# A change to a kernel

A Trainium2 kernel in raw Bass. Each change is traced through the code before it is run; then its result is given, and at the end why.

## The inputs

From the reference program:

~~~python
D_MODEL = 1024
BATCH = 1
SEQ = 256
DEPTH = 1
DEC_BATCH = 1
DEC_SEQ = 1024
PAST_LEN = 512
GRID_W = 64
EPS = 1e-6
H_A = 8
DK = 128
DV = 128
CONV_W = 5
CHUNK = 64
S5_W = 1024
S5_P = 16
S5_G = S5_W // S5_P
S5_N = 64
D_FF = -(-8 * D_MODEL // (3 * 256)) * 256
QKV_DIM = 2 * H_A * DK + H_A * DV
Z_DIM = H_A * DV
IN_DIM = QKV_DIM + Z_DIM + 4 * H_A + S5_W + 2 * D_MODEL
kernel_name = 'bidir_deltanet_s5_prefix_dit_step'
~~~

The reference program's inputs, by name, type and shape:

~~~text
x_prompt: float32 [1, 256, 1024]
x_sample: float32 [1, 1024, 1024]
c: float32 [1, 1024]
state_delta: float32 [1, 1, 2, 8, 128, 128]
state_s5_re: float32 [1, 1, 2, 64, 64]
state_s5_im: float32 [1, 1, 2, 64, 64]
c_ctx: float32 [1024]
w_ada: float32 [1, 1024, 6144]
b_ada: float32 [1, 6144]
norm1: float32 [1, 1024]
w_in: float32 [1, 1024, 7200]
conv_w: float32 [1, 5, 3072]
a_log: float32 [1, 2, 8]
dt_bias: float32 [1, 2, 8]
dn_norm: float32 [1, 128]
w_br_a: float32 [1, 1024, 1024]
s5_a_re: float32 [1, 2, 64, 64]
s5_a_im: float32 [1, 2, 64, 64]
s5_log_dt: float32 [1, 2, 64]
s5_b_re: float32 [1, 2, 64, 64, 16]
s5_b_im: float32 [1, 2, 64, 64, 16]
s5_c_re: float32 [1, 2, 64, 16, 64]
s5_c_im: float32 [1, 2, 64, 16, 64]
s5_d: float32 [1, 64, 16]
w_glu: float32 [1, 1024, 1024]
b_glu: float32 [1, 1024]
w_br_b: float32 [1, 1024, 1024]
w_out: float32 [1, 1024, 1024]
norm2: float32 [1, 1024]
w_gu: float32 [1, 1024, 5632]
w_down: float32 [1, 2816, 1024]
norm_f: float32 [1024]
~~~

## The kernel

This version passes the check below. Parts that the changes do not touch are left out, as marked.

~~~python
from contextlib import ExitStack
import numpy as np
import concourse.bass as bass
from concourse import mybir
F32 = mybir.dt.float32
BF16 = mybir.dt.bfloat16
ALU = mybir.AluOpType
ACT = mybir.ActivationFunctionType
P = 128
D = 1024
KT = D // P
NS, NP_ = 1024, 256
T = NS + NP_
# ... lines 14 to 17 left out
H = 8
# ... lines 19 to 21 left out
NB = NB_S + NB_P
# ... lines 23 to 33 left out
PADW = T + 2 * CONV_W - 2
# ... lines 35 to 47 left out
def constants():
# ... lines 49 to 61 left out
    m = np.ones((2 * 32, T), np.float32)
# ... lines 63 to 66 left out
def setup(nc, ins, outs, consts, ctx):
    K = Names()
    K.nc, K.i, K.o, K.c = nc, ins, outs, consts
    def sb(name, shape, dt=F32, stack=ctx):
        return stack.enter_context(nc.sbuf_tensor(name, list(shape), dt))
    def ps(name, shape, stack):
        return stack.enter_context(nc.psum_tensor(name, list(shape), F32))
    K.phase_sems = []
    def sem(name):
        K.phase_sems.append(nc.alloc_semaphore(name=name))
        return K.phase_sems[-1]
    K.sb, K.ps, K.sem = sb, ps, sem
    K.hn = sb("hn", [P, 2, KT, T], BF16)
    K.w_raw = sb("w_raw", [P, 2, KT, P])
    K.w_pair = sb("w_pair", [P, 2, 2, KT, P], BF16)
    K.ident = sb("ident", [P, P])
    K.ones = sb("ones", [P, P])
    K.eps = sb("eps", [P, 1])
    K.mod = sb("mod", [P, 6 * KT, 2])
    K.vec = sb("vec", [P, 7 * KT + 1])
    K.conv_w = sb("conv_w_t", [P, CONV_W * 3 * H])
    K.norm_g = [K.vec[:, j * KT:(j + 1) * KT] for j in (2, 3, 4)]
    K.b_glu = K.vec[:, 5 * KT:6 * KT]
    K.s5_d = K.vec[:, 6 * KT:7 * KT]
    K.dn_norm = K.vec[:, 7 * KT:7 * KT + 1]
    K.mul1 = sb("mul1", [P, KT, 2])
    K.mul2 = sb("mul2", [P, KT, 2])
    K.w_loaded = [sem("w_loaded_0"), sem("w_loaded_1")]
    K.w_high = sem("w_high")
    K.w_low = sem("w_low")
    K.tile_done = sem("tile_done")
    K.tile_read = [sem("tile_read_0"), sem("tile_read_1")]
    K.ada_in = [sem(f"ada_in_{i}") for i in range(ADA_SLOTS)]
    K.ada_used = sem("ada_used")
    K.ada_sum = sem("ada_sum")
    K.ada_turned = sem("ada_turned")
    K.ada_done = sem("ada_done")
    K.x_spilled = sem("x_spilled")
    K.pulse = sem("pulse")
    K.scratch_x = nc.dram_tensor("scratch_x", [P, KT, T], F32, kind="Internal").ap()
    K.scratch_o = nc.dram_tensor("scratch_o", [H, P, 2, T], BF16, kind="Internal").ap()
    K.scratch_cum = nc.dram_tensor("scratch_cum", [64, T], F32, kind="Internal").ap()
    K.scratch_u = nc.dram_tensor("scratch_u", [KT, P, L5, NC5], F32, kind="Internal").ap()
    K.scratch_g = nc.dram_tensor("scratch_g", [3 * KT, P, T], F32, kind="Internal").ap()
    K.scratch_y = nc.dram_tensor("scratch_y", [KT, P, L5, NC5], F32, kind="Internal").ap()
    K.q = 0
# ... lines 113 to 118 left out
def load_tile(K, sync, q, slot, src, kt=KT):
    sync.wait_ge(K.w_low, 2 * q + slot + 1)
    sync.sem_inc(K.pulse, 1)
    sync.dma_start(K.w_raw[:, slot, 0:kt, :], src.rearrange("(k p) c -> p k c", p=P)).then_inc(K.w_loaded[slot], 16)
def split_high(K, act, q, slot, kt=KT):
    act.wait_ge(K.w_loaded[slot], (q + 1) * 16)
    act.wait_ge(K.tile_done, 2 * q + slot + 1)
    act.activation(K.w_pair[:, slot, 0, 0:kt, :], K.w_raw[:, slot, 0:kt, :], ACT.Copy).then_inc(K.w_high, 1)
def split_low(K, pool, q, slot, kt=KT):
    pool.wait_ge(K.w_high, 2 * q + slot + 1)
    pool.tensor_tensor(K.w_pair[:, slot, 1, 0:kt, :], K.w_raw[:, slot, 0:kt, :], K.w_pair[:, slot, 0, 0:kt, :],
                       ALU.subtract).then_inc(K.w_low, 1)
PASSES = ((0, 0), (0, 1), (1, 0))
def multiply_part(K, pe, slot, out, x, first, n, kt=KT):
    for i in range(first, first + n):
        k, (w, a), (c0, cn) = i // 9, PASSES[i // 3 % 3], CHUNKS[i % 3]
        mm = pe.matmul(out[:, c0:c0 + cn], K.w_pair[:, slot, w, k, :], x[:, a, k, c0:c0 + cn],
                       start=i < 3, stop=i >= 9 * kt - 3)
    if first + n == 9 * kt:
        mm.then_inc(K.tile_done, 1)
def multiply_tile(K, pe, q, slot, out, x, kt=KT):
    pe.wait_ge(K.w_low, 2 * q + slot + 3)
    pe.wait_ge(K.tile_read[slot], q + 1)
    multiply_part(K, pe, slot, out, x, 0, 9 * kt, kt)
def wait_tile(K, eng, q, slot):
    eng.wait_ge(K.tile_done, 2 * q + slot + 3)
def sources(K):
    w = {n: K.i[n][0] for n in ("w_in", "w_br_a", "w_glu", "w_br_b", "w_out")}
    cols = lambda a, j, step, c0: a[:, bass.ds(j * step + c0, P)]
    src = {
        "u": (lambda j, slot: cols(w["w_in"], j, 2 * P, U0 + slot * P), KT),
        "gates": (lambda j, slot: cols(w["w_in"], j, P, (GB0 if slot else GA0) + GATE_J0 * P), KT),
        "branch_a": (lambda j, slot: cols(w["w_br_a"], j, 2 * P, slot * P), KT),
        "glu": (lambda j, slot: cols(w["w_glu"], j, 2 * P, slot * P), KT),
# ... lines 153 to 160 left out
def load_pair(K, sync, q, name, j):
    src, kt = sources(K)[name]
    for slot in range(2):
        load_tile(K, sync, q, slot, src(j, slot), kt)
def low_pair(K, pool, q, name):
    kt = sources(K)[name][1]
    for slot in range(2):
        split_low(K, pool, q, slot, kt)
def stream(K, block, loops, following, before=None):
    order = [n for n, _, _ in loops[1:]] + [following]
    @block.sync
    def _(sync):
        if before:
            before(sync)
        for (name, n, q), after in zip(loops, order):
            with sync.Fori(1, n) as j:
                load_pair(K, sync, q + j, name, j)
            if after:
                load_pair(K, sync, q + n, after, 0)
    @block.gpsimd
    def _(pool):
        for (name, n, q), after in zip(loops, order):
# ... lines 183 to 218 left out
def phase_input(K, x, st):
    nc = K.nc
    with st:
# ... lines 222 to 227 left out
        rstd = K.sb("n1_rstd", [P, T], stack=st)
        tn = K.sb("n1_t", [P, KT, T], stack=st)
# ... lines 230 to 239 left out
        NT = T // P
# ... lines 241 to 244 left out
        with nc.Block() as block:
# ... lines 246 to 267 left out
            def _(pool):
# ... lines 269 to 277 left out
                for s, n in ((K.w_low, 2), (K.tile_done, 2), (K.tile_read[0], 1), (K.tile_read[1], 1)):
                    pool.sem_inc(s, n)
                for t in range(3, NT):
                    pool.wait_ge(s_tr, 2 * (t - 2))
                    load_x(t)
                pool.wait_ge(s_trr, 2 * NT)
                pool.wait_ge(K.ada_used, KT)
                pool.dma_start(K.scratch_x, x[:, :, :]).then_inc(K.x_spilled, 16)
                for k in range(1, KT, 2):
                    pool.wait_ge(s_hi, k + 1)
                    pool.tensor_tensor(K.hn[:, 1, k, :], tn[:, k, :], K.hn[:, 0, k, :], ALU.subtract).then_inc(s_lp, 1)
                pool.wait_ge(s_lp, KT // 2)
            @block.tensor
            def _(pe):
# ... lines 292 to 302 left out
                for t in range(NT):
# ... lines 304 to 324 left out
            def _(act):
# ... lines 326 to 343 left out
                for k in range(KT):
# ... lines 345 to 350 left out
                    act.activation(K.hn[:, 0, k, :], tn[:, k, :], ACT.Copy).then_inc(s_hi, 1)
            @block.vector
            def _(dve):
# ... lines 354 to 361 left out
                for t in range(NT):
# ... lines 363 to 389 left out
                def low(k):
                    dve.wait_ge(s_hi, k + 1)
                    dve.tensor_tensor(K.hn[:, 1, k, :], tn[:, k, :], K.hn[:, 0, k, :], ALU.subtract).then_inc(s_ld, 1)
# ... lines 393 to 401 left out
def rstd_stages(K, st, x, name):
    sq = K.sb(name + "_sq", [P, 2, T], stack=st)
    ss = K.ps(name + "_ss", [P, 1536], st)
    rstd = K.sb(name + "_rstd", [P, T], stack=st)
    s_sq, s_k, s_r = K.sem(name + "_squared"), K.sem(name + "_summed"), K.sem(name + "_rstd_done")
    def act_part(act):
# ... lines 408 to 412 left out
        act.activation(rstd[:, :], ss[:, 0:T], ACT.Ln, scale=1.0 / D, bias=K.eps[:, :])
# ... lines 414 to 422 left out
def norm_modulate(K, st, x, mul, shift, name):
    t = K.sb(name + "_t", [P, 2, T], stack=st)
    act_part, pe_part, rstd, s_r = rstd_stages(K, st, x, name)
    s_t, s_h, s_hi, s_lo = (K.sem(name + n) for n in ("_scaled", "_hn", "_high", "_low"))
    with K.nc.Block() as block:
        @block.scalar
        def _(act):
            act_part(act)
            for k in range(KT):
# ... lines 432 to 437 left out
                act.activation(K.hn[:, 0, k, :], t[:, k % 2, :], ACT.Copy).then_inc(s_hi, 1)
# ... lines 439 to 442 left out
        def _(dve):
            def low(k):
                dve.wait_ge(s_hi, k + 1)
                dve.tensor_tensor(K.hn[:, 1, k, :], t[:, k % 2, :], K.hn[:, 0, k, :], ALU.subtract).then_inc(s_lo, 1)
# ... lines 447 to 455 left out
    K.beta = K.sb("beta", [P, 2, H, NB], stack=outer)
    K.cum = K.sb("cum", [P, 2, H, NB], stack=outer)
    K.gamma = K.sb("gamma", [P, 2, H, NB], stack=outer)
    K.neg_gamma = K.sb("neg_gamma", [P, 2, H, NB], stack=outer)
    K.to_end = K.sb("to_end", [P, 2, H, NB], stack=outer)
    K.carry = K.sb("carry", [P, 2, H, NB], stack=outer)
def phase_decays(K):
    rows = ((0, 0), (1, 32))
    with ExitStack() as st:
        w = K.sb("w_ba", [P, KT, 4 * H], stack=st)
        wp = K.sb("w_ba_pair", [P, 2, 2, KT, 64], BF16, stack=st)
        restart = K.sb("restart_t", [64, T], stack=st)
        par = K.sb("decay_par", [64, 2], stack=st)
        neg_a = K.sb("neg_a", [64, 1], stack=st)
        b_row = K.sb("b_row", [64, T], stack=st)
        s_row = K.sb("s_row", [64, T], stack=st)
        e_row = K.sb("e_row", [64, T], stack=st)
        c_row = K.sb("c_row", [64, T], stack=st)
        end = K.sb("end_rows", [64, NB], stack=st)
# ... lines 475 to 485 left out
        with K.nc.Block() as block:
# ... lines 487 to 514 left out
            def _(pe):
                pe.wait_ge(s_wl, 1)
                for j, out in ((0, pb), (1, pa)):
                    for k in range(KT):
                        for v, a in ((0, 0), (0, 1), (1, 0)):
                            for c0, cn in CHUNKS:
                                mm = pe.matmul(out[0:64, c0:c0 + cn], wp[:, j, v, k, :], K.hn[:, a, k, c0:c0 + cn],
# ... lines 522 to 549 left out
            def _(act):
# ... lines 551 to 556 left out
                act.activation(b_row[:, :], pb[0:64, 0:T], ACT.Sigmoid).then_inc(s_b, 1)
# ... lines 558 to 571 left out
            def _(dve):
                dve.wait_ge(s_par, 64)
                dve.wait_ge(s_mm, 2)
                dve.tensor_scalar(s_row[:, :], pa[0:64, 0:T], par[:, 0:1], None, ALU.add).then_inc(s_dve, 2)
# ... lines 576 to 585 left out
                dve.tensor_copy(end[0:32, :], c_blocks[0:32, :, C - 1])
                dve.tensor_copy(end[32:64, :], c_blocks[32:64, :, 0])
                dve.drain()
                dve.tensor_tensor(diag[:, :, :], end[:, :].unsqueeze(1).to_broadcast([64, 64, NB]),
# ... lines 590 to 606 left out
                dve.tensor_scalar(K.neg_gamma[:, :, :, :], K.gamma[:, :, :, :], -1.0, None, ALU.mult)
                dve.wait_ge(K.ada_done, 3)
                one_plus_scale(K, dve, K.mul2, 1, 4).then_inc(s_mul2, 1)
                dve.wait_ge(s_mul2, 1)
# ... lines 611 to 617 stand in the diff
    gates = [("G", sum(GATES_UNDER.get(x, 0) for x in range(h)) + i) for i in range(GATES_UNDER.get(h, 0))]
    under = [t for t in (("V", h + 1), ("K", h + 2)) if 0 <= t[1] < H] + gates[:3]
    return under, [t for t in (("Z", h + 1), ("Q", h + 2)) if 0 <= t[1] < H] + gates[3:]
TILES = [t for h in range(-2, H) for part in head_tiles(h) for t in part]
# ... lines 622 to 670 left out
def phase_heads(K, outer):
    nc = K.nc
    with ExitStack() as st:
# ... lines 674 to 688 left out
        kd, qg, at, vt = f("kd", 2, NB, C), f("qg", 2, T), f("at", 2, NB, C), f("v_tok", 2, NB, C)
        zs, of = f("zs", 2, T), f("of", NB, C)
        opair = K.sb("o_pair", [P, 2, T], BF16, stack=st)
# ... lines 692 to 759 left out
        q0 = K.q
        K.q += len(TILES) // 2
        SEG = ((0, NS, 0), (NS, NP_, NS + CONV_W - 1))
        pair = lambda i: (q0 + i // 2, i % 2)
# ... lines 764 to 771 left out
        tiles_under_scan = lambda h: head_tiles(h)[0]
        tiles_between = lambda h: head_tiles(h)[1]
        gate_row = lambda i: KT * (i % 2) + i // 2
        u_q = q0 + len(TILES) // 2
        STRETCH = 9
        def chunk_gap(h, j):
            return next(g for g in range(FILL_GAPS) if STRETCH * (g + 1) >= 24 * (j + 1))
        with nc.Block() as block:
            @block.sync
            def _(sync):
# ... lines 782 to 789 left out
                for h in heads:
                    n, m = h + 1, h + 2
                    for t in tiles_under_scan(n)[:1]:
# ... lines 793 to 801 left out
                        for d in range(2):
                            sync.dma_start(qg[:, d, :], decay_row(d, n)).then_inc(s.qg_in[d], 16)
                    if h >= 0:
                        for d in range(2):
                            sync.dma_start(K.o["new_state_delta"][0, 0, d, h], state[:, 2 + d, :]).then_inc(s.s_store, 16)
                    for t in tiles_under_scan(n)[1:2]:
                        weights(t)
                    if is_head(m):
                        if is_head(n):
                            sync.wait_ge(s.full, USE[h, "L2V11"] + 1)
                        for d in range(2):
                            sync.dma_start(flat(mat[:, d]), decay_row(d, m)).then_inc(s.mat_in[d], 16)
                    if h >= 0:
                        sync.wait_ge(s.o_high, h + 1)
                        sync.wait_ge(s.o_low, h + 1)
                        sync.dma_start(K.scratch_o[h], opair[:, :, :]).then_inc(s.o_store, 16)
                    for t in tiles_under_scan(n)[2:] + tiles_between(n):
                        weights(t)
                    if n == LAST:
                        load_pair(K, sync, u_q, "u", 0)
                for c in range(3):
                    sync.wait_ge(s.g_store[c], 16 * HEAD_GATES)
                sync.wait_ge(s.o_store, 16 * H)
                sync.wait_ge(s.s_store, 32 * H)
            @block.gpsimd
            def _(pool):
                def low(t):
# ... lines 829 to 878 left out
                for h in heads:
# ... lines 880 to 887 left out
                    under, rest = tiles_under_scan(n), [t for t in tiles_between(n) if t[0] != "Q"]
# ... lines 889 to 892 left out
                    elif n == LAST:
                        for t in under[1:] + rest:
                            low(t)
                        low_pair(K, pool, u_q, "u")
            @block.tensor
            def _(pe):
                def fill(tiles, first, count):
                    for p in range(first, first + count):
# ... lines 901 to 904 left out
                        if i == 0:
                            if c == 0:
                                pe.wait_ge(K.w_low, 2 * q + slot + 3)
# ... lines 908 to 910 left out
                        mm = pe.matmul(bank[:, 6 + n % 2, 0:cn], K.w_pair[:, slot, w, k, :], K.hn[:, a, k, c0:c0 + cn],
# ... lines 912 to 942 left out
                def scan(h):
                    tiles = tiles_under_scan(h)
                    total, gap = 72 * len(tiles), 0
                    def filler():
                        nonlocal gap
                        first = min(STRETCH * gap, total)
                        gap += 1
                        fill(tiles, first, min(STRETCH * gap, total) - first)
# ... lines 951 to 954 left out
                    for b in range(3):
                        pe.matmul(bank[:, 3 + b, :], zero[:, :], K.hn[:, 0, 0, 0:512], start=True, stop=False, skip_group_check=True)
# ... lines 957 to 1059 left out
                for h in heads:
# ... lines 1061 to 1063 left out
                    else:
                        for t in range(len(tiles_under_scan(h))):
                            fill(tiles_under_scan(h), 72 * t, 72)
# ... lines 1067 to 1069 left out
                    def piece(first, end):
                        a, b = (min(2 * i, 72 * len(after)) for i in (first, end))
# ... lines 1072 to 1123 left out
            def _(act):
                def high_place(i):
                    split_high(K, act, *pair(i))
                def high_after(t):
                    high_place(TILE[t] + 2)
                def chunk(t, c, out, func):
# ... lines 1130 to 1137 left out
                    if c == 2:
                        act.sem_inc(K.tile_read[slot], 1)
# ... lines 1140 to 1148 left out
                def gate_out(h, t, c):
# ... lines 1150 to 1155 left out
                    act.dma_start(K.scratch_g[gate_row(t[1])][:, c0:c0 + cn], dst).then_inc(s.g_store[c], 16)
# ... lines 1157 to 1170 left out
                def z_gate(t, c):
                    c0, cn = CHUNKS[c]
                    stored = sum(GATES_UNDER.get(x, 0) for x in range(t[1]))
# ... lines 1174 to 1182 left out
                def under_scan(h):
                    tiles = tiles_under_scan(h)
# ... lines 1185 to 1253 left out
                for h in heads:
                    n, m = h + 1, h + 2
                    under_scan(h)
                    if h >= 0:
                        act.wait_ge(s.scan_end, h + 1)
                        if h:
                            act.wait_ge(s.o_store, 16 * h)
                        for g, (t0, tn) in enumerate(GROUPS):
# ... lines 1262 to 1268 stand in the diff
                        act.wait_ge(s.silu, SILU["K", m] + 1)
                        rw = raw[:, CONV["K", m] % 2, 2:2 + N]
                        for t0, tn, p0 in SEG:
# ... lines 1272 to 1289 left out
                    if h == LAST:
# ... lines 1291 to 1326 left out
                    if h == LAST:
# ... lines 1328 to 1337 left out
            def _(dve):
# ... lines 1339 to 1362 left out
                def under_scan(h):
# ... lines 1364 to 1367 left out
                    for j, t in enumerate(x for x in tiles_under_scan(h) if x[0] != "G"):
                        first = 2 * (chunk_gap(h, 3 * j + 2) // 3 + 1) if h >= 0 else 0
                        for w in range(CONV_W):
                            taps.setdefault(min(first + w, 16), []).append((t, w))
# ... lines 1372 to 1461 left out
                for h in heads:
                    n, m = h + 1, h + 2
                    under_scan(h)
                    if is_head(n):
# ... lines 1466 to 1473 left out
                        dve.sem_inc(s.kd, 1)
# ... lines 1475 to 1495 left out
                    if is_head(n):
# ... lines 1497 to 1505 left out
                        dve.sem_inc(s.vt, 1)
# ... lines 1507 to 1521 left out
                    if is_head(m):
# ... lines 1523 to 1530 left out
                        dve.sem_inc(s.mat, 1)
# ... lines 1532 to 1538 left out
                    if h in (-2, LAST):
                        close_head(h)
def phase_s5(K):
    nc = K.nc
    q0 = K.q
# ... lines 1544 to 1546 left out
    with ExitStack() as st:
# ... lines 1548 to 1557 left out
        with ExitStack() as s2:
# ... lines 1559 to 1592 left out
            with nc.Block() as block:
                stream(K, block, [("u", KT // 2, q0)], "gates", before=parameters)
                @block.tensor
                def _(pe):
                    places = lambda j: bank[:, 6 + j // 4, (j % 4) * P:(j % 4 + 1) * P]
                    def u_part(i, first, n):
                        q, slot = q0 + i // 2, i % 2
                        if first == 0:
                            pe.wait_ge(K.w_low, 2 * q + slot + 3)
                            pe.wait_ge(K.tile_read[slot], q + 1)
                        multiply_part(K, pe, slot, out[slot], K.hn, first, n)
# ... lines 1604 to 1634 left out
                def _(act):
                    def u_store(i):
                        j, slot = i // 2, i % 2
                        act.wait_ge(s_st[slot], 16 * j + 16)
                        wait_tile(K, act, q0 + j, slot)
                        for t0, c0, n in PARTS5:
                            e = act.activation(u[:, slot, :, c0:c0 + n], out[slot][:, t0:t0 + n * L5].rearrange("p (c t) -> p t c", t=L5), ACT.Copy)
                        e.then_inc(K.tile_read[slot], 1)
                        split_high(K, act, q0 + j + 1, slot)
                        act.wait_ge(K.tile_read[slot], q0 + j + 2)
# ... lines 1645 to 1654 left out
                    for slot in range(2):
                        act.sem_inc(s_st[slot], 16)
# ... lines 1657 to 1791 left out
                    dve.drain()
                    tt(bst[:, :, :, :], bst[:, :, :, :], b2[:, :, :, :], ALU.add)
                    tt(b2st[:, :, :, :], b2st[:, :, :, :], b1[:, :, :, :], ALU.subtract)
        q1 = K.q
# ... lines 1796 to 1804 stand in the diff
        keep, decay = f("scan_keep", [P, 2, POS5]), f("scan_decay", [P, 2, GB, POS5])
        rt = f("rot_tmp", [P, 4, 2, GB, MID5 // 2])
        cc, cq = f("cc", [P, 2, 2, GB, 9, P_S5]), f("cq", [P, 2, 2, GB, 9, P_S5])
        spare = f("c_tmp", [P, GB * (NC5 + POS5)])
# ... lines 1809 to 1857 left out
        def start_unit(t, c, i=0):
            return 120 * t + 48 * c + (1 if c == 2 else 2) * i + (IDLE if t >= GATES else 0)
# ... lines 1860 to 1862 left out
        for t in range(NT):
            for c in range(3):
                chunk_ends.setdefault(start_unit(t, c, 3 * KT - 1) // GAP, []).append((t, c))
# ... lines 1866 to 1869 left out
        with nc.Block() as block:
            @block.sync
            def _(sync):
# ... lines 1873 to 1882 left out
                    for t in range(L5):
                        sync.dma_start(m[t * P_S5:(t + 1) * P_S5, :, :], ks[:, :, (7 - t) * P_S5:(7 - t) * P_S5 + P]).then_inc(s.m_in, 16)
                def store_y(b):
                    sync.wait_ge(s.yread, b + 1)
# ... lines 1887 to 1893 stand in the diff
                    for h in range(H):
                        sync.dma_start(K.hn[:, :, h, :], K.scratch_o[h]).then_inc(s.o_in, 16)
                def next_weights(g):
                    for t in tiles_ended(g):
                        if t == GATES - 1:
                            load_heads()
                        if t + 4 < NT + 2:
# ... lines 1901 to 1968 left out
            def _(pe):
                def fill(g):
                    for t in range(NT):
                        q, slot = tile_of(t)
                        for c, (c0, cn) in enumerate(CHUNKS):
                            if start_unit(t, c) // GAP > g or start_unit(t, c, 3 * KT - 1) // GAP < g:
                                continue
                            out = bank[:, 6 + (3 * t + c) % 2, 0:cn]
                            for i in range(3 * KT):
                                if start_unit(t, c, i) // GAP != g:
                                    continue
                                if i == 0 and c == 0:
                                    pe.wait_ge(K.w_low, 2 * q + slot + 3)
                                    if t:
                                        pe.wait_ge(s.chunk_read, 2 * t)
                                    if t == GATES:
                                        pe.wait_ge(s.o_in, 16 * H)
                                if i == 0 and c == 1 and t:
                                    before = tile_of(t - 1)
                                    pe.wait_ge(K.tile_read[before[1]], before[0] + 2)
# ... lines 1989 to 1991 left out
                                mm = pe.matmul(out, K.w_pair[:, slot, wv, k, :], K.hn[:, a, k, c0:c0 + cn], start=i == 0, stop=i == 3 * KT - 1)
# ... lines 1993 to 2002 left out
                def chunk_inputs(b, d):
                    pe.wait_ge(s.w, b + 1)
                    pe.wait_ge(s.u_in[b % 2], 16 * L5 * (b // 2 + 1))
                    if b or d:
                        pe.wait_ge(s.xread, 2 * b + d)
                    for out, lhs in ((xb, w1), (x2b, w2)):
                        for g in range(GB):
                            mm = pe.matmul(out[:, g, 0:NC5], lhs[:, b % 2, d, g, :], u[:, b % 2, g, :], start=True, stop=True)
                    mm.then_inc(s.x, 1)
# ... lines 2012 to 2039 left out
                            pe.matmul(o, cc[:, b % 2, d, g, k0:k0 + 8, :].rearrange("p k c -> p (k c)"), pq[:, d, 0, g, :], start=False, stop=False, skip_group_check=True)
                            mm = pe.matmul(o, cq[:, b % 2, d, g, k0:k0 + 8, :].rearrange("p k c -> p (k c)"), pq[:, d, 1, g, :], start=False, stop=d == 1, skip_group_check=True)
                    mm.then_inc(s.y, 1)
# ... lines 2043 to 2057 stand in the diff
                            for j in range(2):
                                mm = pe.matmul(bank[:, 2 * d + j, :], K.ones[0:1, :], ends[d][:, j * 512:(j + 1) * 512], start=True, stop=True)
                            mm.then_inc(s.fin_u, 1)
                    outputs(b)
# ... lines 2062 to 2067 left out
            def _(act):
                def store_chunks(g):
                    for t, c in chunk_ends.get(g, ()):
# ... lines 2071 to 2080 left out
                        i = act.activation(out, bank[:, 6 + n % 2, 0:cn], ACT.Sigmoid if t < GATES else ACT.Copy)
                        if c == 2:
                            i.then_inc(K.tile_read[slot], 1)
                            act.wait_ge(K.tile_read[slot], q + 2)
# ... lines 2085 to 2087 left out
                        place = KT * (t % 2) + GATE_J0 + t // 2 if t < GATES else 2 * KT + t - GATES
                        act.dma_start(K.scratch_g[place][:, c0:c0 + cn], out).then_inc(s.stored[n % 3], 16)
                        if c == 2:
                            split_high(K, act, *tile_of(t + 2))
# ... lines 2092 to 2160 left out
                for r in range(3):
                    act.wait_ge(s.stored[r], 16 * NT)
            @block.vector
            def _(dve):
# ... lines 2165 to 2197 left out
                def scan(b, d):
# ... lines 2199 to 2209 left out
                    first = firsts[d][0]
                    dve.tensor_copy(gd[:, :, first:first + 1], h0[:, d, blk].unsqueeze(2))
# ... lines 2212 to 2246 left out
                    dve.drain().then_inc(s.fin_t, 1)
                dve.wait_ge(s.fin_c, 1)
                dve.tensor_copy(w1[:, 0, 0, 0, :], bank[:, 0, 0:P]).then_inc(s.fin_d, 1)
# ... lines 2250 to 2257 stand in the diff
        out = [K.ps(f"b_out{s}", [P, 1536], st) for s in range(2)]
        yu = K.sb("glu_yu", [P, 2, 2, L5, NC5], stack=st)
        sg = [tmp[:, 0, :], tmp[:, 1, :]]
# ... lines 2261 to 2267 stand in the diff
        s_y, s_hi, s_lo = (K.sem("b_" + n) for n in ("y", "high", "low"))
# ... lines 2269 to 2274 stand in the diff
            def _(sync):
                def load_slice(k):
                    if k >= 2:
                        sync.wait_ge(s_g, k - 1)
                    for dst, src in ((y, K.scratch_y), (u, K.scratch_u)):
                        sync.dma_start(dst[k % 2], src[k]).then_inc(s_in[k % 2], 16)
                def load_parts(j):
                    if j >= 2:
# ... lines 2283 to 2296 stand in the diff
                load_pair(K, sync, q1, "branch_b", 0)
                load_parts(1)
                load_pair(K, sync, q1 + 1, "branch_b", 1)
                load_parts(2)
                load_parts(3)
                load_pair(K, sync, q1 + 2, "branch_b", 2)
                load_parts(4)
                load_parts(5)
                load_pair(K, sync, q1 + 3, "branch_b", 3)
                load_parts(6)
                load_parts(7)
# ... lines 2308 to 2314 stand in the diff
                    if j < GATE_J0:
                        pool.wait_ge(s_sa, j + 1)
                    pool.wait_ge(s_parts[j % 2], 48 * (j // 2 + 1))
                    pool.tensor_tensor(parts(j)[:, 0, :], parts(j)[:, 0, :], parts(j)[:, 1, :], ALU.mult).then_inc(s_ga, 1)
# ... lines 2319 to 2331 stand in the diff
                for j in range(KT):
                    if j == 0:
                        pe.wait_ge(s_lo, KT)
                    multiply_tile(K, pe, q1 + j // 2, j % 2, out[j % 2], ys2)
            @block.scalar
            def _(act):
                for k in range(KT):
                    act.wait_ge(s_v, k + 1)
                    if k >= 2:
                        act.wait_ge(s_slo, k - 1)
                    for t0, c0, n in PARTS5:
                        i = act.activation(g[k % 2][:, t0:t0 + n * L5].rearrange("p (c t) -> p t c", t=L5), y[k % 2][:, :, c0:c0 + n], ACT.Gelu_apprx_tanh)
# ... lines 2344 to 2349 stand in the diff
                        act.wait_ge(s_y, k - 1)
                    wait_tile(K, act, q, slot)
                    act.activation(sg[slot], out[slot][:, 0:T], ACT.Sigmoid, bias=K.b_glu[:, k:k + 1]).then_inc(K.tile_read[slot], 1)
                    split_high(K, act, q + 1, slot)
                    act.wait_ge(s_y, k + 1)
                    act.activation(ys2[:, 0, k, :], yy[slot], ACT.Copy).then_inc(s_hi, 1)
                def gates(j):
# ... lines 2357 to 2359 left out
                gates(0)
                for j in range(KT):
                    split_high(K, act, q1 + j // 2 + 1, j % 2)
                    act.wait_ge(s_mg, j + 1)
                    act.activation(ys[:, 0, j, :], parts(j)[:, 0, :], ACT.Copy).then_inc(s_mhi, 1)
                    if j + 1 < GATE_J0:
                        gates(j + 1)
            @block.vector
            def _(dve):
                def low(k):
                    dve.wait_ge(s_shi, k + 1)
                    dve.tensor_tensor(ys[:, 1, k, :], g[k % 2], ys[:, 0, k, :], ALU.subtract).then_inc(s_slo, 1)
# ... lines 2372 to 2381 left out
                dve.wait_ge(s_slo, KT)
                for k in range(KT):
                    if k >= 2:
                        dve.wait_ge(s_lo, k - 1)
                    dve.tensor_tensor(yy[k % 2], ys[:, 0, k, :], ys[:, 1, k, :], ALU.add)
                    dve.drain()
                    dve.wait_ge(K.tile_read[k % 2], q0 + k // 2 + 2)
                    dve.tensor_tensor(yy[k % 2], yy[k % 2], sg[k % 2], ALU.mult).then_inc(s_y, 1)
                    low2(k)
                for j in range(KT):
# ... lines 2392 to 2396 left out
                    dve.tensor_tensor(parts(j)[:, 2, :], out[slot][:, 0:T], parts(j)[:, 2, :], ALU.mult).then_inc(K.tile_read[slot], 1)
                    dve.wait_ge(K.tile_read[slot], q + 2)
# ... lines 2399 to 2401 left out
                    dve.tensor_tensor(ys[:, 1, j, :], parts(j)[:, 0, :], ys[:, 0, j, :], ALU.subtract).then_inc(s_mlo, 1)
                dve.wait_ge(s_mlo, KT)
def add_product(K, dve, q, j, slot, out, x, gate, done):
# ... lines 2405 to 2409 left out
    i.then_inc(K.tile_read[slot], 1)
HALF = T // 2
# ... lines 2412 to 2417 left out
def phase_tail(K, x, ys, ys2):
    nc = K.nc
    parts = MLP_PARTS
    q0 = K.q
    down_q = [q0 + KT // 2 + KT // 2 * p for p in range(len(parts))]
    K.q = down_q[-1] + KT // 2
# ... lines 2424 to 2426 left out
    NT = T // P
    with ExitStack() as st:
# ... lines 2429 to 2432 left out
        sq = K.sb("t_sq", [P, 2, T], stack=st)
        tn = K.sb("t_norm", [P, 2, T], stack=st)
        total = K.sb("t_total", [P, T], stack=st)
        rcol = K.sb("t_rcol", [P, NT], stack=st)
# ... lines 2437 to 2439 left out
        ys_line = line(ys)
        comb_a = line(K.hn).rearrange("p (i a k t) -> p i a k t", i=4, a=2, k=KH)
# ... lines 2442 to 2449 left out
        rows = line(K.hn).bitcast(F32).rearrange("p (n d) -> p n d", d=D)
        piece = lambda buf, i: buf[:, i // 2, HALF * (i % 2):HALF * (i % 2 + 1)]
        first, u2, u3, sg1 = (piece(tn, i) for i in range(4))
# ... lines 2453 to 2468 left out
        e_first, e_sg1, e_sg2, e_hi = (K.sem("e_" + n) for n in ("first", "silu_lo", "silu_hi", "act_high"))
# ... lines 2470 to 2490 left out
        lo_half, hi_half = slice(0, HALF), slice(HALF, T)
# ... lines 2492 to 2505 left out
        with nc.Block() as block_:
            @block_.sync
            def _(sync):
                def load_gate_up(m):
                    if not starts_part(m):
                        sync.wait_ge(g_lo, 7 * (m - 1) + 6)
                    for slot in range(2):
                        if starts_part(m):
                            q = down_q[part_of[m]] - 1 if m == 0 else down_q[part_of[m] - 1] + KT // 2 - 1
                            sync.wait_ge(K.w_low, 2 * q + slot + 3)
                        src = wgu[:, m * P + slot * D_FF:m * P + slot * D_FF + P]
                        sync.dma_start(K.w_raw[:, slot, :, :], src.rearrange("(k p) c -> p k c", p=P)).then_inc(g_in, 16)
                with sync.Fori(1, KT // 2) as j:
                    load_pair(K, sync, q0 + j, "out", j)
                load_gate_up(0)
                for p, (f0, n) in enumerate(parts):
# ... lines 2522 to 2524 left out
                    for j in range(KT // 2):
                        load_pair(K, sync, down_q[p] + j, f"down_{p}", j)
                    if p + 1 < len(parts):
                        load_gate_up(f0 + n)
                for t in range(NT):
# ... lines 2530 to 2532 left out
                sync.wait_ge(f_out, 16 * NT)
            @block_.gpsimd
            def _(pool):
# ... lines 2536 to 2556 left out
                for i in range(KT):
                    if i < KT - 2:
                        split_low(K, pool, q0 + i // 2 + 1, i % 2)
                    if 1 <= i < KT - 1:
                        add_square(i, s_sq, s_tot)
                wait_tile(K, pool, q0 + KT // 2 - 1, 1)
# ... lines 2563 to 2590 left out
            def _(pe):
                def product_part(i, k):
                    o = group[GROUP_OF[i]]
                    begin, end = i not in (2, 6), i not in (0, 1)
                    for n, (w, a) in enumerate(PASSES):
                        for h in range(2):
                            mm = pe.matmul(o[:, h, :], op(i, w)[:, k * P:(k + 1) * P], comb(i, a, k)[:, h * N320:(h + 1) * N320],
                                           start=begin and k == 0 and n == 0, stop=end and k == KH - 1 and n == 2, skip_group_check=True)
                    return mm
                def wait_group(m, i):
                    if starts_part(m) and i in (0, 1, 3, 4) and m:
                        q = down_q[part_of[m] - 1] + KT // 2 - 1
                        for slot in ((0,), (), (), (0, 1), (1,))[i]:
                            pe.wait_ge(K.tile_read[slot], q + 2)
# ... lines 2605 to 2624 left out
                with pe.Fori(0, KT // 2) as j:
                    for slot in range(2):
                        multiply_tile(K, pe, q0 + j, slot, out[slot], ys)
                pe.wait_ge(s_tot, KT - 2)
                pe.wait_ge(K.tile_read[0], q0 + KT // 2 + 1)
# ... lines 2630 to 2636 left out
                pe.wait_ge(K.tile_read[1], q0 + KT // 2 + 1)
# ... lines 2638 to 2658 left out
                for p, (f0, n) in enumerate(parts):
# ... lines 2660 to 2663 left out
                    pe.wait_ge(K.w_low, 2 * q + 3)
                    pe.wait_ge(K.tile_read[0], q + 1)
# ... lines 2666 to 2668 left out
                    multiply_part(K, pe, 0, out[0], acts, 0, 9 * (n - 1), n)
                    pe.wait_ge(e_lo, 2 * (f0 + n))
                    multiply_part(K, pe, 0, out[0], acts, 9 * (n - 1), 9, n)
                    multiply_tile(K, pe, q, 1, out[1], acts, n)
                    if p < len(parts) - 1:
                        for j in range(1, KT // 2):
                            for slot in range(2):
                                multiply_tile(K, pe, q + j, slot, out[slot], acts, n)
                def turn_rows(k, c):
# ... lines 2678 to 2681 left out
                    for j in range(min(4, NT - 4 * c)):
# ... lines 2683 to 2685 left out
                for i in range(2, KT):
                    q, slot = last_q + i // 2, i % 2
                    pe.wait_ge(K.w_low, 2 * q + slot + 3)
                    pe.wait_ge(K.tile_read[slot], q + 1)
                    for c in range(3):
                        multiply_part(K, pe, slot, out[slot], acts, third * c, third, last_n)
# ... lines 2692 to 2695 left out
                pe.wait_ge(K.tile_read[0], last_q + KT // 2 + 1)
                for t in range(NT):
                    pe.matmul(out[0][:, t:t + 1], total[:, t * P:(t + 1) * P], K.ones[:, 0:1], start=t == 0, stop=False, skip_group_check=True)
                pe.wait_ge(f_sq, KT)
                for t in range(NT):
# ... lines 2701 to 2705 left out
            def _(act):
                def high_op(m, i):
# ... lines 2708 to 2713 left out
                    if starts_part(m) and i < 4:
                        q = q0 + KT // 2 - 1 if m == 0 else down_q[part_of[m] - 1] + KT // 2 - 1
# ... lines 2716 to 2729 left out
                def copy_first(m):
                    act.wait_ge(g_done, 7 * m + 1)
                    act.activation(half_view(first), group[0], ACT.Copy).then_inc(e_first, 1)
                for i in range(KT):
                    if i < KT - 2:
                        split_high(K, act, q0 + i // 2 + 1, i % 2)
                    act.wait_ge(K.tile_read[i % 2], q0 + i // 2 + 2)
# ... lines 2737 to 2762 left out
                for m in range(FT):
# ... lines 2764 to 2766 left out
                    def prepare(i):
                        if not ends_part(m):
                            high_op(m + 1, i)
                        elif i in (1, 3):
                            act.wait_ge(g_done, 7 * m + i + 1)
                            split_high(K, act, down_q[p], i // 2, n)
# ... lines 2773 to 2789 left out
                    if ends_part(m) and p < len(parts) - 1:
                        for j in range(1, KT // 2):
                            for slot in range(2):
                                split_high(K, act, down_q[p] + j, slot, n)
                        for i in range(7):
                            high_op(m + 1, i)
                for i in range(KT):
                    if i < KT - 2:
                        split_high(K, act, last_q + i // 2 + 1, i % 2, last_n)
# ... lines 2799 to 2808 left out
                act.activation(rcol[:, :], out[0][:, 0:NT], ACT.Ln, scale=1.0 / D, bias=K.eps[:, :])
# ... lines 2810 to 2812 left out
                for t in range(0, NT, 2):
# ... lines 2814 to 2816 left out
            def _(dve):
                dve.wait_ge(s_x, 16)
                with dve.Fori(0, KT // 2) as j:
                    for slot in range(2):
                        add_product(K, dve, q0 + j, 2 * j + slot, slot, out[slot], x, 2, None)
# ... lines 2822 to 2848 left out
                for m in range(FT):
# ... lines 2850 to 2854 left out
                    dve.tensor_tensor(half_view(u2), half_view(first), group[1], ALU.add).then_inc(e_u2, 1)
# ... lines 2856 to 2878 left out
                def copy_rows(k):
                    for c in range(3):
                        n = min(4, NT - 4 * c)
# ... lines 2882 to 2884 left out
                for i in range(KT):
# ... lines 2886 to 2891 left out
                    dve.sem_inc(K.tile_read[i % 2], 1)
# ... lines 2893 to 2898 left out
                for t in range(1, NT, 2):
                    dve.tensor_scalar(rows[:, t, :], rows[:, t, :], rcol[:, t:t + 1], None, ALU.mult).then_inc(f_row_dve, 1)
def build(nc, ins, outs, consts):
    with ExitStack() as ctx:
        K = setup(nc, ins, outs, consts, ctx)
        with ExitStack() as st:
            decay_buffers(K, st)
            with ExitStack() as early:
                x = K.sb("x_t", [P, KT, T], stack=early)
# ... lines 2908 to 2918 left out
        with ExitStack() as st:
            mg = K.sb("merged", [P, KT, T], stack=st)
            ys = K.sb("ys", [P, 2, KT, T], BF16, stack=st)
            ys2 = K.sb("ys2", [P, 2, KT, T], BF16, stack=st)
            phase_branches(K, mg, ys, ys2)
            phase_tail(K, mg, ys, ys2)
# ... lines 2925 to 2941 left out
~~~

## The check

Each version is built for the chip and then run in the instruction-level simulator with its race detector on. The run must end, and the outputs must be finite and agree with the reference within bounds. A version can fail by a data race, a semaphore race, a deadlock, NaN or inf, wrong values, a read of memory that it has not written, or a refusal by the build. The simulator fills memory that was never written with NaN and refuses most reads of bytes that still belong to an earlier tile.

## Change 1, to the kernel above

~~~diff
--- before.py
+++ after.py
@@ -611,7 +611,7 @@
 LAST = H - 1
 GROUPS = ((0, 4), (4, 4), (8, 2))
 HALVES = ((0, 5), (5, 5))
-GATES_UNDER = {h: 1 for h in range(H - 2)} | {H - 2: 2, H - 1: 4}
+GATES_UNDER = {h: 1 for h in range(H - 2)} | {H - 2: 2}
 HEAD_GATES = sum(GATES_UNDER.values())
 GATE_J0 = HEAD_GATES // 2
 def head_tiles(h):
@@ -1262,7 +1262,7 @@
                             act.activation(osq[:, t0:t0 + tn, :], quad(bank[:, 3 + g, :], tn), ACT.Square).then_inc(s.o_sq, 1)
                     if is_head(n):
                         level1(h, "V")
-                    if h >= 0:
+                    if h >= 0 and len(tiles_under_scan(h)) > 2:
                         high_after(tiles_under_scan(h)[2])
                     if is_head(m):
                         silu_of(("K", m))
@@ -1796,9 +1796,9 @@
         NB = G_S5 // GB
         NE = MID5 + 1
         GATES = 2 * KT - HEAD_GATES
-        NT = KT + GATES
+        NT = KT - 2 + GATES
         K.q += NT // 2
-        GAP = 24
+        GAP = 2 * NT
         IDLE = 4 * GAP
         nat_c, nat_s = f("rot_cos", [P, 2, GB, NE]), f("rot_sin", [P, 2, GB, NE])
         tcs, tss = f("pos_cos", [P, 2, GB, POS5]), f("pos_sin", [P, 2, GB, POS5])
@@ -1887,7 +1887,7 @@
                     for t in range(L5):
                         sync.dma_start(sy[t][:, b * GB:(b + 1) * GB, :], y[t * P_S5:(t + 1) * P_S5, :, :]).then_inc(s.y_out, 16)
                 def load_weights(t):
-                    name, j = ("gates", t // 2) if t < GATES else ("branch_a", (t - GATES) // 2) if t < NT else ("glu", 0)
+                    name, j = ("gates", t // 2) if t < GATES else ("branch_a", (t - GATES) // 2)
                     load_tile(K, sync, *tile_of(t), src[name][0](j, t % 2))
                 def load_heads():
                     wait_tile(K, sync, *tile_of(GATES - 1))
@@ -2043,15 +2043,17 @@
                 fill(0)
                 turn_weights(0)
                 kernel_rows(0)
+                chunk_inputs(0, 0)
                 for b in range(NB):
-                    chunk_inputs(b, 0)
                     fill(4 * b + 1)
                     if b < NB - 1:
                         turn_weights(b + 1)
                     chunk_inputs(b, 1)
                     fill(4 * b + 2)
                     fill(4 * b + 3)
-                    if b == NB - 1:
+                    if b < NB - 1:
+                        chunk_inputs(b + 1, 0)
+                    else:
                         pe.wait_ge(s.fin_in, 32)
                         pe.wait_ge(s.xread, 2 * NB)
                         for d in range(2):
@@ -2250,8 +2252,9 @@
 def one(x, j):
     return x[:, bass.ds(j, 1), :].rearrange("p o t -> p (o t)")
 def phase_branches(K, x, ys, ys2):
-    q0 = K.q
-    K.q += KT
+    qa = K.q
+    q0 = qa + 1
+    K.q += KT + 1
     q1 = q0 + KT // 2
     tmp = K.hn[:, :, :, :].rearrange("p a k t -> p (a k t)").bitcast(F32).rearrange("p (n t) -> p n t", t=T)
     with ExitStack() as st:
@@ -2261,7 +2264,8 @@
         yy = [tmp[:, 2, :], tmp[:, 3, :]]
         y = [yu[:, i, 0, :, :] for i in range(2)]
         u = [yu[:, i, 1, :, :] for i in range(2)]
-        g = sg
+        g = [x[:, 0, :], x[:, 1, :]]
+        late = [x[:, 2, :], x[:, 3, :]]
         parts = lambda j: tmp[:, 2:5, :] if j % 2 else tmp[:, 5:8, :]
         s_in = [K.sem("glu_in_0"), K.sem("glu_in_1")]
         s_v, s_g, s_shi, s_slo = (K.sem("glu_" + n) for n in ("sum", "gelu", "high", "low"))
@@ -2269,6 +2273,7 @@
         s_parts = [K.sem("b_parts_0"), K.sem("b_parts_1")]
         s_ga, s_gb, s_mg, s_mhi, s_mlo, s_x = (K.sem("b_" + n) for n in ("gated_a", "gated_b", "merged", "merged_high", "merged_low", "x_in"))
         s_sa, s_sb = K.sem("b_gate_a"), K.sem("b_gate_b")
+        s_late, s_late_out = K.sem("b_late_copied"), K.sem("b_late_stored")
         K.x_in = s_x
         with K.nc.Block() as block:
             @block.sync
@@ -2283,14 +2288,22 @@
                         sync.wait_ge(s_mlo, j - 1)
                     elif j:
                         sync.wait_ge(s_lo, KT)
+                    else:
+                        wait_tile(K, sync, qa, 1)
                     for i in range(3):
                         sync.dma_start(parts(j)[:, i, :], K.scratch_g[(0, 2 * KT, KT)[i] + j]).then_inc(s_parts[j % 2], 16)
                 for k in range(3):
                     load_slice(k)
-                load_pair(K, sync, q0 + 1, "glu", 1)
+                load_pair(K, sync, q0, "glu", 0)
                 for k in range(3, KT):
                     load_slice(k)
+                for slot in range(2):
+                    sync.wait_ge(s_late, slot + 1)
+                    sync.dma_start(K.scratch_g[3 * KT - 2 + slot], late[slot]).then_inc(s_late_out, 16)
                 load_parts(0)
+                load_pair(K, sync, q0 + 1, "glu", 1)
+                sync.wait_ge(s_late_out, 32)
+                sync.wait_ge(s_slo, KT)
                 sync.dma_start(x[:, :, :], K.scratch_x).then_inc(s_x, 16)
                 for j in range(2, KT // 2):
                     load_pair(K, sync, q0 + j, "glu", j)
@@ -2308,7 +2321,7 @@
                 load_pair(K, sync, q1 + 4, "out", 0)
             @block.gpsimd
             def _(pool):
-                for j in range(1, KT // 2):
+                for j in range(KT // 2):
                     low_pair(K, pool, q0 + j, "glu")
                 for j in range(KT):
                     split_low(K, pool, q1 + j // 2, j % 2)
@@ -2319,13 +2332,15 @@
                 low_pair(K, pool, q1 + 4, "out")
             @block.tensor
             def _(pe):
-                pe.wait_ge(K.w_low, 2 * q0 + 4)
                 for slot in range(2):
-                    pe.wait_ge(K.tile_read[slot], q0 + 1)
-                for k in range(KT):
-                    pe.wait_ge(s_slo, k + 1)
+                    multiply_tile(K, pe, qa, slot, out[slot], K.hn)
+                for first, end in ((0, 3), (3, 4), (4, 5), (5, 6), (6, 7), (7, 8)):
+                    pe.wait_ge(s_slo, end)
                     for slot in range(2):
-                        multiply_part(K, pe, slot, out[slot], ys, 9 * k, 9)
+                        if first == 0:
+                            pe.wait_ge(K.w_low, 2 * q0 + slot + 3)
+                            pe.wait_ge(K.tile_read[slot], q0 + 1)
+                        multiply_part(K, pe, slot, out[slot], ys, 9 * first, 9 * (end - first))
                 for j in range(1, KT // 2):
                     for slot in range(2):
                         multiply_tile(K, pe, q0 + j, slot, out[slot], ys)
@@ -2344,6 +2359,12 @@
                     i.then_inc(s_g, 1)
                     act.wait_ge(s_g, k + 1)
                     act.activation(ys[:, 0, k, :], g[k % 2], ACT.Copy).then_inc(s_shi, 1)
+                    if k in (2, 4):
+                        slot = k // 2 - 1
+                        wait_tile(K, act, qa, slot)
+                        act.activation(late[slot], out[slot][:, 0:T], ACT.Copy).then_inc(s_late, 1)
+                        act.sem_inc(K.tile_read[slot], 1)
+                        split_high(K, act, q0, slot)
                 for k in range(KT):
                     q, slot = q0 + k // 2, k % 2
                     if k >= 2:
~~~

### Trace

1. The hunks in order.
   - `GATES_UNDER` loses `H - 1: 4`, which changes `HEAD_GATES`, `GATE_J0`, `TILES` and `u_q`.
   - ScalarE's `high_after(tiles_under_scan(h)[2])` gains a length guard.
   - S5: `NT = KT - 2 + GATES`, `GAP = 2 * NT`, and `K.q` moves.
   - `load_weights` no longer falls back to `glu`.
   - `chunk_inputs(b + 1, 0)` moves ahead of `outputs(b)`. This touches `xb`, `x2b`, `s.x`, `s.xread` and `s.u_in`.
   - `phase_branches` gets a pair `qa`. `g` moves from `tmp` to `x[0:2]`, and `late` is `x[2:4]`. New semaphores are `s_late` and `s_late_out`.
   - Sync, pool, PE and ScalarE now handle the last two branch_a tiles and glu pair 0.

2. Counts. `HEAD_GATES` = 6 + 2 = 8 and `GATE_J0` = 4. `TILES` has 32 + 8 = 40 entries, an even number, so `u_q = q0 + 20`. `GATES` = 8, `NT` = 14, `GAP` = 28. `gate_row` fills rows 0..3 and 8..11. S5 gate tiles use `KT * (t % 2) + 4 + t // 2`, giving rows 4..7 and 12..15. Branch_a tiles t = 8..13 fill rows 16..21. Rows 22 and 23 are left for the late pair, which stores to `3 * KT - 2 + slot`. All 24 rows have one writer.

3. Heads. At h = 6 the under tiles are V7, G, G (36, 37, 38) and Z7 is 39. At h = 7 both lists are empty. High parts for 40 and 41 follow tiles 38 and 39, through `high_after(...[2])` at h = 6 and the Z7 place. Sync loads u at h = 6, waiting on `w_low` of tiles 38 and 39, which come from the same head. At h = 7, `total = 0`, so `fill(tiles, 0, 0)` is empty, and `piece` is limited by `72 * len(after)`. The printed indexed read of `[2]` is guarded. Lines 880 to 887, 889 to 892 and 1185 to 1253 are left out; the printed slices take an empty list.

4. S5 schedule. The last unit is 120·13 + 96 + 23 + 112 = 1791, and 1791 // 28 = 63. The old one was 1535 // 24 = 63, so all units stay inside the same windows.
   Could a chunk start in the very window where the chunk it waits for ends? Chunk (t,1) ends at 120t+94 and (t+1,0) starts 26 later, less than the new gap of 28. Sharing a window needs (120t+94) mod 28 to be 0 or 1. 120t is a multiple of 4, and 94 leaves 2 modulo 4, as does the sum modulo 28's factor 4, so neither value occurs. The idle shift of 112 is four whole windows. The other distances are 50 (c0 to c2) and 49 (c2 to the next c1). This closes on the arithmetic.

5. The hn reload. Tile 7 ends at unit 959, window 34; tile 8 starts at 1072, window 38. `load_heads` waits for tile 7 through `wait_tile`, and PE waits `s.o_in, 16 * H` at `t == GATES`. Any lateness is a delay, not a race.

6. Weights. `t + 4 < NT + 2` loads up to t = 15. For t = 14 and 15, `(t - GATES) // 2` = 3, which is branch_a pair 3, slots 0 and 1. `K.q += 7` makes pair 14/15 equal to `qa`. `split_high(tile_of(t + 2))` at t = 12, 13 splits them. In `phase_branches`, `q0 = qa + 1`, `q1 = q0 + 4`, and the out pair `q1 + 4` = qa + 9 equals the new `K.q`, which is the tail's `q0`.

7. The moved `chunk_inputs`. Order of `s.x` increments stays (0,0), (0,1), (1,0), ... For (b+1,0) it waits `s.w >= b+2`, whose `turn_weights(b + 1)` was issued earlier in iteration b. It also waits `s.xread >= 2b+2`, fed by the reader of (b,1), whose matmuls are also earlier. `u` and `w1` are indexed by `b % 2`, and `outputs(b)` still uses the other half of `u`. No printed wait needs `outputs(b)` first.
   Is there a write-after-read that the old order supplied? `pq[:, d, ...]` has no `b % 2`. Previously `s.x` for (b+1,0) was also behind `outputs(b)` on PE; now it is not. Whether the scan's writer of `pq` waits on `s.y` lies in lines 2199 to 2246, left out. The same holds for the bank of `kernel_rows(b + 1)`. This stays open as a possible race with no printed line showing it.

8. PE in `phase_branches`. `multiply_tile(qa, slot, out[slot], K.hn)` waits `w_low` and `tile_read >= qa+1`, both met by S5. The glu pieces (0,3), (3,4) ... (7,8) cover all 72 steps per slot. Only 63 + 9 = 72 increments `tile_done`, slot 0 before slot 1.

9. The late copy. ScalarE issues `activation(late[slot], ...).then_inc(s_late, 1)` and then `act.sem_inc(K.tile_read[slot], 1)` with no wait. A separate increment can fire before the copy ends, as the Trainium skill's PSUM page warns. Can PE overwrite `out[slot]` under the copy? PE also waits `K.w_low, 2 * q0 + slot + 3` before the first glu matmul. That needs the pool's `split_low`, which needs `w_high` from `split_high(K, act, q0, slot)`. This is a ScalarE instruction behind the copy, and the same page calls the ScalarE queue strict FIFO. Its completion increment therefore follows the copy. The kernel uses the same inference where only the last gelu of `PARTS5` increments `s_g`. Closed by the `w_low` wait.

10. Liveness. ScalarE at k = 2 waits for tile (qa,0), which PE computes without any glu input. `split_high(q0, slot)` needs the load, issued before slices 3..7. PE's wait for `w_low` of slot 1 is met after k = 4, and ScalarE's gelu loop never waits on glu products. Sync waits `s_g` up to 6, then `s_late`. Pool now starts at j = 0. No cycle.

11. Memory aliases. `tmp` lies over `K.hn`. `load_parts(0)` writes `tmp[5:8]` after `wait_tile(K, sync, qa, 1)`. VectorE writes `yy` after `s_slo >= KT`, which implies ScalarE passed k = 4 and its wait for tile (qa,1). `sg` is written after the same wait. `g` and `late` occupy x[0:4]; the load of `scratch_x` waits `s_late_out >= 32` and `s_slo >= KT`, and each low waits `s_shi`, so both readers of `g` are done. Rows 22 and 23 are read by `load_parts(6)` and `load_parts(7)`, issued after the `s_late_out` wait. The copies are ScalarE PSUM to SBUF in fp32, which is legal.

12. Weighing. No printed line gives a fault. The riskiest printed access is PE's reuse of `out[slot]` after the late copy, closed by `pe.wait_ge(K.w_low, 2 * q0 + slot + 3)`. The remaining risk is a race over `pq` or a PSUM bank from the earlier `chunk_inputs`, resting on lines left out. The forecast is a pass.

Verdict before the run: it passes the check (chance of passing: 68 in 100).

### Result

The version deadlocked.

~~~text
DeadlockException: Deadlock detected!
simulate(): machine quiescent with 12 timeline(s) still parked — deadlock:
  Core 0: ACT waits for SP, SP waits for ACT.
  The program has branches, so an instruction said to be still to come may never run.
  Core 0: ACT is stuck at I-11760 (EventSemaphore, just before kernel.py:126): w_loaded_0 (Sem100) is 320 and must be >= 336. SP I-1201 (DMACopy, kernel.py:122) would add 16, but comes 3 instructions after I-1197, where SP is stuck; 31 more instructions would add to it.
  Core 0: SP is stuck at I-1197 (EventSemaphore, just before kernel.py:817): h_o_high (Sem183) is 6 and must be >= 7. ACT I-11822 (Activation, kernel.py:1322) would add 1, but comes 46 instructions after I-11760, where ACT is stuck; 1 more instruction would add to it.
  Core 0: DVE is stuck at I-13676 (TensorScalarPtr, kernel.py:1451): h_full (Sem145) is 212 and m
~~~

## Trying a fix

The message, cut at DVE's line, shows a cycle. ACT needs `w_loaded_0` at 336 = 16 * 21, so pair 20, slot 0; SP needs `h_o_high` at 7, so h = 6. Dropping `H - 1: 4` shortened `TILES` to 40, so tile 40 is now the first u tile. At h = 6 `high_after(tiles_under_scan(h)[2])` follows tile 38 and splits tile 40. SP loads u only after `sync.wait_ge(s.o_high, h + 1)`, an increment ACT reaches 46 instructions later. Before, tile 40 was a gate loaded by `[:1]` and tile 41 one loaded by `[1:2]`, both ahead of that wait. The repair must load the u tiles at those two places. Moving only slot 0 could leave the same slip for tile 41, split after Z7; delaying ACT would touch left-out places.

~~~diff
--- before.py
+++ after.py
@@ -790,4 +790,6 @@
                 for h in heads:
                     n, m = h + 1, h + 2
+                    if n == LAST:
+                        load_tile(K, sync, u_q, 0, sources(K)["u"][0](0, 0))
                     for t in tiles_under_scan(n)[:1]:
                         weights(t)
@@ -805,4 +807,6 @@
                         for d in range(2):
                             sync.dma_start(K.o["new_state_delta"][0, 0, d, h], state[:, 2 + d, :]).then_inc(s.s_store, 16)
+                    if n == LAST:
+                        load_tile(K, sync, u_q, 1, sources(K)["u"][0](0, 1))
                     for t in tiles_under_scan(n)[1:2]:
                         weights(t)
@@ -818,6 +822,4 @@
                     for t in tiles_under_scan(n)[2:] + tiles_between(n):
                         weights(t)
-                    if n == LAST:
-                        load_pair(K, sync, u_q, "u", 0)
                 for c in range(3):
                     sync.wait_ge(s.g_store[c], 16 * HEAD_GATES)
~~~

Both u tiles are loaded before SP's wait for `s.o_high`, at the places where tiles 40 and 41 were loaded in the passing version, with the same `w_low` counts of 41 and 42. Each tile is still loaded once, so later pairs keep their counts. The pool's `low_pair` for u stays where it was. What remains is a second fault that the deadlock hid, most likely in the moved `chunk_inputs` or the late pair; the printed waits there look sufficient. Chance of passing: 77 in 100.

The patched version passed the check.

The run shows that this cycle is gone, and the check found no fault behind it; nothing was run on a chip. What step 7 left open about the moved `chunk_inputs` still rests on left-out lines. The patch cures the fault and gives up nothing of the change. "The repair must load the u tiles at those two places" is too strong: the message asks only that tile 40's load no longer stand behind `sync.wait_ge(s.o_high, h + 1)` while its split stands ahead of the increment of `s.o_high`. Tile 41's load needs the same only if its split also comes ahead of that increment, and the lines that would show this are left out. That tile 40 was loaded by the `[:1]` loop is borne out by the context of the patch, which prints `weights(t)` as its body; the definition of `weights` is left out.

## Why change 1 failed

The rule comes from the code and the message: a wait cannot be met by an instruction queued behind one that waits back. Before the change, the four gate tiles of the last head stood between Z7 and u, so the split after tile 38 never asked for a u tile. The cycle uses only in-order streams and semaphores, so a chip would hang too (not run).

The trace in hindsight. Step 3 went wrong. It wrote "Sync loads u at h = 6, waiting on `w_low` of tiles 38 and 39", and took that as the load's only condition. It never set the load against `sync.wait_ge(s.o_high, h + 1)`, printed just above it in the same pass, although it had itself placed the high part of tile 40 at h = 6.

The kernel before the change gave the hint: it issues the first two tiles of the next head ahead of the `o_high` wait. With that list empty, u inherits their indices but not their place.

ScalarE's increment of `s.o_high` stands in left-out lines; that it comes behind the split of tile 40 is known from the message.

Step 10's "No cycle" covered only `phase_branches`, so step 12's "No printed line gives a fault" claimed more than had been checked. The counts in steps 2, 4 and 6 recount correctly, and the patched version leaves them as they are.

To carry over. When a change gives some tiles the indices that other tiles held, compare where the issuing queue now loads those indices with where the consumer first waits for them, and follow every wait in front of the load.
